# A change to a kernel

A Trainium2 kernel in raw Bass. Each change is traced through the code before it is run; then its result is given, and at the end why.

## The inputs

From the reference program:

~~~python
D_MODEL = 1024
BATCH = 1
SEQ = 128
DEPTH = 1
DEC_BATCH = 1
DEC_SEQ = 128
PAST_LEN = 128
GRID_W = 64
POOL_WIDTH = 512
POOL_GROUPS = 4
POOL_GROUP_DIM = POOL_WIDTH // POOL_GROUPS
POOL_WINDOWS = (2, 4, 8, 16)
RWKV_WIDTH = 512
RWKV_HEAD_SIZE = 64
RWKV_HEADS = RWKV_WIDTH // RWKV_HEAD_SIZE
DECAY_LORA = 64
AAA_LORA = 64
GATE_LORA = 128
N_EXPERTS = 32
TOP_K = 4
D_FF = 1024
SWIGLU_ALPHA = 1.702
SWIGLU_LIMIT = 7.0
RMS_EPS = 1e-6
GN_EPS = 1e-5 * RWKV_HEAD_SIZE
N_MOD = 6
OFF_R = POOL_WIDTH
OFF_MERGE = OFF_R + 3 * RWKV_WIDTH + 2 * DECAY_LORA + 2 * AAA_LORA + GATE_LORA
IN_COLS = OFF_MERGE + 2 * D_MODEL
SHIFT_COLS = OFF_MERGE - OFF_R
kernel_name = "pool_birwkv7_moe_prefix_dit"
~~~

The reference program's inputs, by name, type and shape:

~~~text
x_prompt: float32 [1, 128, 1024]
x_sample: float32 [1, 128, 1024]
state_fwd: float32 [1, 1, 8, 64, 64]
state_bwd: float32 [1, 1, 8, 64, 64]
c: float32 [1, 1024]
c_ctx: float32 [1024]
w_mod: float32 [1, 1024, 6144]
b_mod: float32 [1, 6144]
norm_mix_w: float32 [1, 1024]
w_in: float32 [1, 1024, 4480]
b_merge: float32 [1, 2048]
pool_w: float32 [1, 4, 128, 128]
pool_scale: float32 [1, 512]
w_pool_out: float32 [1, 512, 1024]
shift_mu: float32 [1, 1920]
decay_w0: float32 [1, 2, 512]
decay_w2: float32 [1, 2, 64, 512]
iclr_a0: float32 [1, 2, 512]
iclr_a2: float32 [1, 2, 64, 512]
gate_w2: float32 [1, 128, 512]
k_k: float32 [1, 512]
k_a: float32 [1, 512]
r_k: float32 [1, 8, 64]
ln_x_w: float32 [1, 512]
ln_x_b: float32 [1, 512]
w_rwkv_out: float32 [1, 512, 1024]
w_o: float32 [1, 1024, 1024]
norm_ffn_w: float32 [1, 1024]
router_w: float32 [1, 1024, 32]
router_b: float32 [1, 32]
expert_w_gu: float32 [1, 32, 1024, 2048]
expert_b_gu: float32 [1, 32, 2048]
expert_w_down: float32 [1, 32, 1024, 1024]
expert_b_down: float32 [1, 32, 1024]
norm_final_w: float32 [1024]
~~~

## The kernel

This version passes the check below. Parts that the changes do not touch are left out, as marked.

~~~python
import concourse.bass as bass
from concourse import mybir
from contextlib import ExitStack
F32 = mybir.dt.float32
I32 = mybir.dt.int32
U32 = mybir.dt.uint32
ALU = mybir.AluOpType
ACT = mybir.ActivationFunctionType
AX = mybir.AxisListType
P = 128
D = 1024
T = 128
NS = 2
# ... lines 14 to 24 left out
NE = 32
FF = 1024
SLOTS = 64
EXTRA = 16
ITEMS = NE + EXTRA + 1
# ... lines 30 to 45 left out
def front_chunks():
    out, at = [], {}
    def add(kind, i, slot):
# ... lines 49 to 67 left out
    for i in range(8):
        add("A", i, i)
    for n, k in enumerate((("R", 6), ("R", 7), ("B", 0), ("R", 2), ("B", 1), ("B", 2), ("R", 3), ("B", 3), ("B", 4), ("R", 0),
                           ("B", 5), ("B", 6), ("R", 1), ("B", 7), ("B", 8), ("R", 4), ("B", 9), ("B", 10), ("R", 5), ("B", 11),
                           ("B", 12))):
        add(k[0], k[1], n % FRING)
    for i in range(2):
        add("P", i, i)
    for i in range(13, 16):
        add("B", i, i - 8)
    for i, slot in enumerate((2, 3, 4, 5, 6, 7, 6, 7)):
        add("M", i, slot)
    add("PO", 0, 6)
    add("PO", 1, 7)
    add("RO", 0, 10)
    for i, slot in enumerate((0, 1, 4, 5)):
        add("WO", i, slot)
    add("RO", 1, 8)
# ... lines 86 to 96 left out
def trunk_kernel(nc, A, O, scratch):
    ctx = ExitStack()
    sems = {}
    def S(name):
        if name not in sems:
            sems[name] = ctx.enter_context(nc.semaphore(name))
        return sems[name]
# ... lines 104 to 107 left out
    ones = sb("ones", [P, P])
    upp = sb("upp", [P, P])
    mqr = sb("mqr", [P, 2, 2, P])
# ... lines 111 to 119 left out
    eidx = sb("eidx", [P, P])
# ... lines 121 to 141 left out
    stat = sb("stat", [P, 8])
# ... lines 143 to 197 left out
    x2t = bt[:].rearrange("p d s c t -> p (d s c t)").rearrange("p (s c) -> p s c", s=NS)
# ... lines 199 to 201 left out
    scale2 = area[:, 1024:3072].rearrange("p (s c) -> p s c", s=NS)
    shift2 = [area[:, 3072:4096], pr[:, 8:12, :].rearrange("p m t -> p (m t)")]
# ... lines 204 to 226 left out
    top8 = sb("top8", [P, NS, 8])
# ... lines 228 to 234 left out
    rank = sb("rank", [P, NS, NE])
# ... lines 236 to 239 left out
    cnt = sb("cnt", [NE, 8])
    fl = sb("fl", [NE, 3])
    posc = sb("posc", [NE, 3])
    oh16 = sb("oh16", [NE, 3, EXTRA])
    e16 = sb("e16", [NE, 2, EXTRA])
    item = sb("item", [1, ITEMS + 1], I32)
    base = sb("base", [P, ITEMS])
    fstat = sb("fstat", [P, 4])
    banks = [ctx.enter_context(nc.psum_tensor(f"bank{i}", [P, 512], F32)) for i in range(8)]
# ... lines 249 to 261 left out
    AFTER = {n: i + 1 for names in (
        ("prmT", "xnT", "prbT", "pcnt", "gate0", "gate1", "s0", "norm", "inorm", "vt0", "vt1", "rk", "pooled", "mixed"),
        ("grow", "mean", "var", "istd", "shift", "shiftb", "logits", "rank", "pos", "list")) for i, n in enumerate(names)}
    IDENT, MASKS, LISTS = 1, 2, 3
    block = ctx.enter_context(nc.Block())
    @block.sync
    def _(sp):
# ... lines 269 to 348 left out
        def expert(it, e):
            for u in range(NU):
                sp.wait_ge(S("chunk_used"), it * NU + (u + 1 - NU))
                expert_unit(e, u)
        with sp.Fori(1, NE - 1) as it:
            expert(it, it)
        sp.wait_ge(S("items_ready"), 1)
        n_items = sp.value_load(item[0:1, ITEMS:ITEMS + 1], min_val=NE, max_val=NE + EXTRA)
        with sp.Fori(NE - 1, n_items) as it:
            expert(it, sp.value_load(item[0:1, bass.ds(it, 1)], min_val=0, max_val=NE - 1))
        sp.wait_ge(S("stored"), 96)
    @block.gpsimd
    def _(pool):
        g = nc.gpsimd
        n = [0]
        def step(ins):
            n[0] += 1
            ins.then_inc(S("pool_step"), 1)
            pool.wait_ge(S("pool_step"), n[0])
        def signal(ins, name, count):
            ins.then_inc(S(name), 1)
            pool.wait_ge(S(name), count)
        def keep(dst, src, pattern, op, fill, b=0, cm=1):
            step(g.affine_select(out=dst, in_=src, compare_op=op, fill=fill, base=b, pattern=pattern,
                                 channel_multiplier=cm))
        def build_spread():
            step(g.memset(spread[:], 0.0))
            for q in range(NT):
                ins = g.affine_select(out=spread[:].rearrange("p (h c) -> p h c", h=2), in_=spread[:].rearrange("p (h c) -> p h c", h=2),
                                      compare_op=ALU.not_equal, fill=1.0, base=-32 * q, pattern=[[-1, 2], [0, HS]], channel_multiplier=1)
                if q < NT - 1:
                    step(ins)
            signal(ins, "spread_ready", 1)
        step(g.memset(ident[:], 0.0))
        step(g.memset(ones[:], 1.0))
        keep(ident[:], ident[:], [[-1, P]], ALU.not_equal, 1.0)
        step(g.memset(epsr[:], RMS_EPS))
        step(g.memset(epsg[:], GN_EPS))
        step(g.memset(cpad[:], 0.0))
        signal(g.memset(rowlo[:], 0.0), "consts_ready", IDENT)
        keep(upp[:], ones[:], [[1, P]], ALU.is_gt, 0.0, cm=-1)
        keep(mqr[:, 0, 0, :], ones[:], [[1, P]], ALU.is_gt, 0.0, cm=-1)
        keep(mqr[:, 0, 1, :], ones[:], [[1, P]], ALU.is_ge, 0.0, cm=-1)
        keep(mqr[:, 1, 0, :], ones[:], [[-1, P]], ALU.is_gt, 0.0)
        keep(mqr[:, 1, 1, :], ones[:], [[-1, P]], ALU.is_ge, 0.0)
        step(g.memset(rowlo[0:HS, :], 1.0))
        step(g.memset(hsum[:], 0.0))
        for h in range(2):
            r = slice(h * HS, (h + 1) * HS)
            step(g.memset(hsum[r, h:h + 1], 1.0))
        step(g.memset(bones[:], 0.0))
        step(g.memset(bmean[:], 0.0))
        for h in range(2):
            step(g.memset(bones[h * HS:(h + 1) * HS, h * HS:(h + 1) * HS], 1.0))
            step(g.memset(bmean[h * HS:(h + 1) * HS, h * HS:(h + 1) * HS], 1.0 / HS))
# ... lines 404 to 410 stand in the diff
        step(g.iota(iotai[:], [[0, P]], base=0, channel_multiplier=1))
        step(g.tensor_copy(eidx[:], iotai[:]))
        step(g.tensor_copy(iota3[:], iota2[:, 0:3]))
        step(g.iota(item[:, 0:NE], [[1, NE]], base=0, channel_multiplier=0))
        step(g.memset(item[:, NE:ITEMS + 1], 0))
        signal(g.tensor_scalar(thr3[:], iota2[:, 0:3], float(SLOTS), float(SLOTS), ALU.mult, ALU.add), "consts_ready", LISTS)
        pool.wait_ge(S("pu_mm"), 2)
        signal(g.memset(ring[:, 0:2, :], 0.0), "yz_ready", 1)
        def bonus(j):
            src = (bt, kt_)[j]
            for d in range(2):
                g.tensor_tensor(bfin[:, d, :, :], src[:, d, 0, :, :], fin[:, d, :].unsqueeze(2).to_broadcast([P, NT, T]),
                                ALU.mult).then_inc(S("bf_ready"), 1)
        pool.wait_ge(S("front_mm"), AFTER["rk"])
        pool.wait_ge(S("fin_ready"), 1)
        pool.wait_ge(S("scan_ops_ready"), 1)
        bonus(0)
        pool.wait_ge(S("bk_done"), 2)
        bonus(1)
        pool.wait_ge(S("merge_mm"), 8)
        signal(g.memset(ring[:, 4:6, :], 0.0), "yz_ready", 2)
        pool.wait_ge(S("grow_ready"), 1)
        pool.dma_start(scratch.rearrange("g s (k p) -> (g s k) p", p=P), grow).then_inc(S("gates_out"), 16)
        pool.wait_ge(S("gates_out"), 16)
        pool.wait_ge(S("x6_mm"), 2)
        step(g.memset(s0p, 0.0))
        for h in range(2):
            r = slice(h * HS, (h + 1) * HS)
            signal(g.tensor_copy(s0p[r, :, h, :], s0t[r, :, :]), "s0p_ready", h + 1)
        pool.wait_ge(S("y_mm"), 2)
        for s in range(NS):
            pool.dma_start(gbc[:, s, :], scratch[0, s:s + 1, :].to_broadcast([P, D])).then_inc(S("gbc_in"), 16)
        for s in range(NS):
            pool.dma_start(scale2[:, s, :], scratch[2, s:s + 1, :].to_broadcast([P, D])).then_inc(S("mod_in"), 16)
        for s in range(NS):
            pool.dma_start(shift2[s], scratch[3, s:s + 1, :].to_broadcast([P, D])).then_inc(S("mod_in"), 16)
        pool.wait_ge(S("yn_ready"), 1)
        signal(g.memset(zero, 0.0), "zero_ready", 1)
        for r in range(4):
# ... lines 450 to 456 stand in the diff
        pool.dma_start(wbuf, A["norm_final_w"].rearrange("(a n) -> a n", a=1).to_broadcast([P, D])).then_inc(S("wfin_in"), 16)
    @block.tensor
    def _(pe):
        mm = nc.tensor.matmul
        tr = nc.tensor.transpose
        pe.wait_ge(S("consts_ready"), IDENT)
        pe.wait_ge(S("rows_a_in"), 96)
        tr(banks[0][:, 0:96], rows_a[:], ident[0:96, 0:96]).then_inc(S("front_mm"), 1)
        for s in range(NS):
            pe.wait_ge(S("xn_ready"), s + 1)
            for k in range(KT):
                b = banks[1 + k // 2]
                last = tr(b[:, (k % 2) * TT + s * T:(k % 2) * TT + (s + 1) * T], xn[:, s, k * P:(k + 1) * P], ident[:])
        last.then_inc(S("front_mm"), 1)
        def mod_rows(kind, b, out, done):
            r = b % MC
            arrived(pe, AT[kind, b])
            w = ring_in(AT[kind, b])
            for k in range(2):
                for j in range(MG):
                    last = mm(out[32 * j:32 * (j + 1), :], cpad[:, 2 * r + k, :], w[:, k, j * MW:(j + 1) * MW],
                              start=(r + k == 0), stop=(r == MC - 1 and k == 1))
            last.then_inc(S(done), 1)
        def mod_turn(rows, out, done):
            for h in range(2):
                last = tr(out[:, h * P:(h + 1) * P], rows[:, h * P:(h + 1) * P], ident[:])
            last.then_inc(S(done), 1)
        pe.wait_ge(S("cpad_ready"), 1)
        for g in range(2):
            for r in range(MC):
                mod_rows("A", MC * g + r, banks[MODA_BANK[g]][:, 0:TT], "moda_mm")
                if g and r < MC - 1:
                    if r == 0:
                        pe.wait_ge(S("consts_ready"), MASKS)
                    mm(banks[6][:, :], ones[:], mqr[:].rearrange("p d k t -> p (d k t)"), start=True, stop=True)
# ... lines 492 to 515 left out
        pe.wait_ge(S("consts_ready"), MASKS)
        pe.wait_ge(S("mrow_ready"), 2)
        for _ in range(2):
            mm(banks[5][:, :], ones[:], mqr[:].rearrange("p d k t -> p (d k t)"), start=True, stop=True)
        mm(banks[5][:, :], ones[:], pband[:].rearrange("p g t -> p (g t)"), start=True, stop=True).then_inc(S("front_mm"), 1)
# ... lines 521 to 861 left out
        def grow_turn():
            pe.wait_ge(S("gcol_ready"), 1)
            pe.wait_ge(S("bk_ready"), 4)
            tr(banks[6][0:64, 0:P], gcol[:].rearrange("p g s k -> p (g s k)"), ident[:]).then_inc(S("late_mm"), 1)
# ... lines 866 to 900 left out
        last.then_inc(S("late_mm"), 1)
# ... lines 902 to 917 left out
        last.then_inc(S("late_mm"), 1)
# ... lines 919 to 924 left out
        last.then_inc(S("late_mm"), 1)
# ... lines 926 to 930 left out
        last.then_inc(S("late_mm"), 1)
        branch("RO", kk, "rout_mm", range(KT))
        pe.wait_ge(S("shift_ready"), 1)
        mm(banks[7][:, NE:NE + NS * NE], ones[0:NE, :], lg[0:NE, :, :].rearrange("p s e -> p (s e)"), start=True, stop=True).then_inc(S("late_mm"), 1)
        def x1_turn(c):
            for s in range(NS):
                pe.wait_ge(S("wo_used"), 2 * c + s + 1)
                for k in (2 * c, 2 * c + 1):
                    last = tr(banks[XT[2 * (c % 2) + k % 2]][:, s * T:(s + 1) * T], x[:, s, k * P:(k + 1) * P], ident[:])
            last.then_inc(S("x1t_mm"), 1)
        def logits(c):
            pe.wait_ge(S("x1a_ready"), c + 1)
            pe.wait_ge(S("x1d_ready"), c + 1)
            for k in (2 * c, 2 * c + 1):
                for s in range(NS):
                    last = mm(banks[4 + s][:, 0:NE], hnT[:, k, s * T:(s + 1) * T], rws[:, s, k, :], start=(k == 0), stop=(k == KT - 1))
            return last
        def zero_sums(j):
            mm(banks[j][:, :], zero, mqr[:].rearrange("p d k t -> p (d k t)"), start=True, stop=True)
        pe.wait_ge(S("rout_used"), KT)
        for c in range(4):
            arrived(pe, AT["WO", c])
            for s in range(NS):
                n = 2 * c + s
                if n >= 2:
                    pe.wait_ge(S("wo_used"), n - 1)
                for k in range(KT):
# ... lines 958 to 976 stand in the diff
        for s in range(NS):
            last = mm(banks[7][0:NE, 64:65], sel[:, s, :], ones[:, 0:1], start=(s == 0), stop=(s == 1))
        last.then_inc(S("late_mm"), 1)
        def gather():
            for s in range(NS):
                for h in range(2):
                    last = mm(banks[6][h * SLOTS:(h + 1) * SLOTS, :], p2[:, s, 0:SLOTS], x2t[:, s, h * 512:(h + 1) * 512],
                              start=(s == 0), stop=(s == NS - 1))
            last.then_inc(S("gathered"), 1)
        def gather_turn():
            for jj in range(2):
                for i in range(2):
# ... lines 989 to 1016 stand in the diff
                for h in range(2):
# ... lines 1018 to 1030 stand in the diff
            pe.wait_ge(S("pw_ready"), it + 1)
            for s in range(NS):
                last = tr(banks[7][:, s * T:(s + 1) * T], pw[:, s, :], ident[:])
            last.then_inc(S("pwt_done"), 1)
            pe.wait_ge(S("g_ready"), it + 1)
            for h in range(2):
                q = slice(h * NE, (h + 1) * NE)
                last = mm(G[h * SLOTS:(h + 1) * SLOTS, :], sele[q, :], bdn[q, :], start=True, stop=False)
            last.then_inc(S("sele_used"), 1)
            pe.wait_ge(S("act_ready"), it + 1)
            for i in range(4):
                last = tr(L[:, i * P:(i + 1) * P], act_[:, i::4], ident[:])
            last.then_inc(S("actT_done"), 1)
            pe.wait_ge(S("sel_ready"), it + 2)
            gather()
            pe.wait_ge(S("actT_ready"), it + 1)
            for u in range(DN_UNITS):
                j = 2 * (GU_UNITS + u)
                pe.wait_ge(S(f"slot{j}_full"), it * 16 + 16 * (FRONT_USES[j] + 1))
                w = ring[:, j:j + 2, :].rearrange("p g (i n) -> p (g i) n", i=2)
                for i in range(4):
                    for h in range(2):
                        last = mm(G[h * SLOTS:(h + 1) * SLOTS, :], actT[:, i, u, :], w[:, i, h * 512:(h + 1) * 512],
                                  start=False, stop=(u == DN_UNITS - 1 and i == 3))
                last.then_inc(S("chunk_used"), 1)
            pe.wait_ge(S("xgt_ready"), it + 2)
            gather_turn()
            pe.wait_ge(S("pwt_ready"), it + 1)
            pe.wait_ge(S("ysb_ready"), it + 1)
            for s in range(NS):
                for h in range(2):
                    r = slice(h * SLOTS, (h + 1) * SLOTS)
                    last = mm(banks[2 * s + h][:, :], pwt[r, s, :], ysb[r, :], start=False, stop=True, skip_group_check=True)
                last.then_inc(S(("scattered_ctx", "scattered_lat")[s]), 1)
# ... lines 1065 to 1071 stand in the diff
        with pe.Fori(NE - 1, n_items) as it:
            expert(it)
    @block.scalar
    def _(act):
        af = nc.scalar.activation
        act.wait_ge(S("x_in"), 32)
        act.wait_ge(S("consts_ready"), IDENT)
        for s in range(NS):
            af(junk[:, s, :], x[:, s, :], ACT.Square, accum_out=stat[:, s:s + 1]).then_inc(S("sq_done"), 1)
        act.wait_ge(S("sq_done"), 2)
        af(stat[:, 2:4], stat[:, 0:2], ACT.Sqrt, bias=epsr[:], scale=1.0 / D).then_inc(S("rms1_ready"), 1)
        act.wait_ge(S("prm_ready"), 1)
        af(csig[:].rearrange("p s k -> p (s k)"), prm[:, 0:16], ACT.Sigmoid).then_inc(S("csig_ready"), 1)
        for g in range(2):
            act.wait_ge(S("moda_mm"), MC * (g + 1))
            af(mrow_a[:, g, :], banks[MODA_BANK[g]][:, 0:TT], ACT.Copy).then_inc(S("mrow_ready"), 1)
        act.wait_ge(S("front_mm"), AFTER["xnT"])
        act.wait_ge(S("moda_ready"), 1)
        for k in range(4):
            for s in range(NS):
                o = (k % 2) * TT + s * T
                last = af(hnT[:, k, s * T:(s + 1) * T], banks[1 + k // 2][:, o:o + T], ACT.Identity,
                          bias=moda[:, 0, k, s:s + 1], scale=moda[:, 1, k, s:s + 1])
            last.then_inc(S("hna_ready"), 1)
        def raw_out(n):
            act.wait_ge(S("proj_done"), n + 1)
# ... lines 1098 to 1261 left out
        z_out(0, 1)
        u_out(0, 0)
        u_out(0, 1)
        z_out(1, 0)
        z_out(1, 1)
        act.wait_ge(S("state_mm"), 1)
        act.wait_ge(S("leaf_ready"), 2)
        for h in range(2):
            r = slice(h * HS, (h + 1) * HS)
            for dd in range(2):
                last = af(so[r, dd * NT:(dd + 1) * NT, :], banks[2 + dd][r, :].rearrange("p (q k) -> p q k", q=NT)[:, :, r], ACT.Copy)
        last.then_inc(S("state_copied"), 1)
        u_out(1, 0)
        u_out(1, 1)
        act.wait_ge(S("state_copied"), 1)
        for dd in range(2):
            for h in range(2):
                act.dma_start(O[2 + dd][0, 0].rearrange("(q h) v k -> h v q k", h=2)[h],
                              so[h * HS:(h + 1) * HS, dd * NT:(dd + 1) * NT, :]).then_inc(S("stored"), 16)
        act.wait_ge(S("late_mm"), AFTER["var"])
        act.wait_ge(S("y_evac"), 2)
        af(hst, banks[5][:, 0:TT], ACT.Sqrt, bias=epsg[:], scale=1.0 / HS).then_inc(S("gstd_ready"), 1)
        def x1_out(c):
            act.wait_ge(S("x1t_mm"), c + 1)
            af(hnT[:, 2 * c, :], banks[XT[2 * (c % 2)]][:, 0:TT], ACT.Copy).then_inc(S("x1a_ready"), 1)
        for n in range(8):
# ... lines 1288 to 1294 stand in the diff
        af(stat[:, 6:8], stat[:, 4:6], ACT.Sqrt, bias=epsr[:], scale=1.0 / D).then_inc(S("rms2_ready"), 1)
        act.wait_ge(S("top_ready"), 1)
        for s in range(NS):
            last = af(tw[:, s, :], top8[:, s, 0:4], ACT.Exp, bias=fstat[:, s:s + 1])
        last.then_inc(S("exp_ready"), 1)
        def gathered_out(n):
            act.wait_ge(S("gathered"), n)
            af(xgt, banks[6][:, :], ACT.Copy).then_inc(S("xgt_ready"), 1)
        def gather_turn_out(n):
            act.wait_ge(S("xgT_done"), n)
            af(xg.rearrange("p k h s -> p (k h s)"), banks[6][:, :], ACT.Copy).then_inc(S("xg_ready"), 1)
        gathered_out(1)
        gather_turn_out(1)
        def expert(it):
            act.wait_ge(S("g_ready"), it + 1)
            af(sgb, gsb, ACT.Sigmoid, scale=ALPHA).then_inc(S("sg_ready"), 1)
            act.wait_ge(S("pwt_done"), it + 1)
            af(pwt.rearrange("p s t -> p (s t)"), banks[7][:, 0:TT], ACT.Copy).then_inc(S("pwt_ready"), 1)
            gathered_out(it + 2)
            act.wait_ge(S("chunk_used"), it * NU + NU)
            af(ysb, banks[4][:, :], ACT.Copy).then_inc(S("ysb_ready"), 1)
            gather_turn_out(it + 2)
        with act.Fori(0, NE - 1) as it:
            expert(it)
        act.wait_ge(S("items_ready"), 1)
        n_items = act.value_load(item[0:1, ITEMS:ITEMS + 1], min_val=NE, max_val=NE + EXTRA)
        with act.Fori(NE - 1, n_items) as it:
            expert(it)
        for s in range(NS):
            act.wait_ge(S("res_ready"), s + 1)
            af(hnT[:, 4 * s:4 * s + 4, :].rearrange("p k t -> p (k t)"), x[:, s, :], ACT.Square, accum_out=fstat[:, s:s + 1]).then_inc(S("sq_done"), 1)
            act.wait_ge(S("sq_done"), 11 + s)
            af(fstat[:, 2 + s:3 + s], fstat[:, s:s + 1], ACT.Sqrt, bias=epsr[:], scale=1.0 / D).then_inc(S("rms3_ready"), 1)
# ... lines 1328 to 1331 left out
    def _(dve):
        v = nc.vector
        MUL, ADD, SUB = ALU.mult, ALU.add, ALU.subtract
        n = [0]
        def step(ins):
            n[0] += 1
            ins.then_inc(S("dve_step"), 1)
        def sync():
            dve.wait_ge(S("dve_step"), n[0])
        def own(ins):
            step(ins)
            sync()
        def last_of(name, count):
            dve.wait_ge(S(name), count)
# ... lines 1346 to 1352 left out
        own(v.reciprocal(stat[:, 0:2], stat[:, 2:4]))
        for s in range(NS):
            v.tensor_scalar(xn[:, s, :], x[:, s, :], stat[:, s:s + 1], None, MUL).then_inc(S("xn_ready"), 1)
        last_of("prm_ready", 1)
# ... lines 1357 to 1359 left out
        own(v.tensor_tensor(par2[:], par4[:, 0:2], par4[:, 2:4], ADD))
# ... lines 1361 to 1364 left out
        step(v.tensor_scalar(mu[:, 0, :], m15, -1.0, 1.0, MUL, ADD))
# ... lines 1366 to 1369 left out
        v.tensor_scalar(kam[:], prb[:, 31:35], -1.0, 1.0, MUL, ADD).then_inc(S("prb_ready"), 1)
        dve.wait_ge(S("modat_mm"), 2)
        for g in range(2):
            step(v.tensor_tensor(moda[:, g, :, :].rearrange("p (j h) s -> p h j s", h=2),
                                 banks[6][:, g * MW:(g + 1) * MW].rearrange("p (h j s) -> p h j s", h=2, j=MG)[:, :, :, 0:NS],
                                 prm[:, 16 + KT * g:16 + KT * (g + 1)].rearrange("p (j h) -> p h j", h=2).unsqueeze(3).to_broadcast([P, 2, MG, NS]), ADD))
        sync()
        v.scalar_tensor_tensor(moda[:, 1, :, :], moda[:, 1, :, :], 1.0, col(prm[:, 64:72], NS), ADD, MUL).then_inc(S("moda_ready"), 1)
        last_of("moda_ready", 1)
        dve.wait_ge(S("front_mm"), AFTER["xnT"])
        for k in range(4, KT):
            for s in range(NS):
                o = (k % 2) * TT + s * T
                last = v.tensor_scalar(hnT[:, k, s * T:(s + 1) * T], banks[1 + k // 2][:, o:o + T], moda[:, 1, k, s:s + 1],
                                       moda[:, 0, k, s:s + 1], MUL, ADD)
            last.then_inc(S("hnd_ready"), 1)
        dve.wait_ge(S("consts_ready"), MASKS)
        step(v.tensor_scalar(tri[:, 0, 0:T], mqr[:, 0, 0, :], rowlo[:], None, SUB))
        step(v.tensor_scalar(tri[:, 0, T:T + 1], ones[:, 0:1], rowlo[:], None, SUB))
        step(v.tensor_scalar(tri[:, 1, T:T + 1], rowlo[:], -1.0, None, ADD))
        v.tensor_scalar(tri[:, 1, 0:T], mqr[:, 1, 1, :], rowlo[:], -1.0, ADD, ADD).then_inc(S("tri_ready"), 1)
# ... lines 1391 to 1393 left out
        own(v.reciprocal(cbuf, banks[5][:, :]))
        own(v.tensor_tensor(pbf, pbf, cbuf, MUL))
        v.tensor_tensor(pband[:], pband[:], bc(ident[:], 4), SUB).then_inc(S("pband_ready"), 1)
        last_of("prb_ready", 1)
        sync()
        def mix(n):
# ... lines 1400 to 1404 left out
            def add(dst, src, j):
                return v.scalar_tensor_tensor(dst, src, mu[:, j, ct:ct + 1], dst, MUL, ADD)
            og, rg = o_[:, T:TT].rearrange("p (r c) -> p r c", c=GRID_W), r_[:, T:TT].rearrange("p (r c) -> p r c", c=GRID_W)
            step(add(o_[:, 1:T], r_[:, 0:T - 1], 1))
            own(add(og[:, :, 1:], rg[:, :, :-1], 3))
            step(add(o_[:, 0:T - 1], r_[:, 1:T], 2))
            own(add(og[:, :, :-1], rg[:, :, 1:], 4))
            own(add(og[:, 1:, :], rg[:, :-1, :], 5))
            add(og[:, :-1, :], rg[:, 1:, :], 6).then_inc(S("mix_done"), 1)
        def scan_ops(s):
# ... lines 1415 to 1425 left out
            last_of("scan_ops_ready", s + 1)
        for t in range(3):
            mix(t)
        for i in range(4):
            dve.wait_ge(S("z_done"), i % 2 + 1)
            v.tensor_tensor(sig[:, i // 2, i % 2, :], banks[4 + i][:, :], w0row[:, i // 2, :], ADD).then_inc(S("zb_ready"), 1)
        for t in range(3, 7):
            mix(t)
        last_of("mix_done", 7)
# ... lines 1435 to 1440 left out
        for d in range(2):
            for q in range(NT):
                step(v.tensor_scalar(kd[:, d, q, :], aa[:, d, q, :], prb[:, 31 + q:32 + q], kam[:, q:q + 1], MUL, ADD))
# ... lines 1444 to 1449 left out
        v.reciprocal(hst, hst).then_inc(S("inorm_ready"), 1)
# ... lines 1451 to 1458 left out
        last_of("mix_done", 11)
        last_of("kk_ready", 1)
# ... lines 1461 to 1469 left out
        v.tensor_copy(tick[:], ones[:, 0:1]).then_inc(S("fin_ready"), 1)
        for t in range(12, 15):
            mix(t)
        last_of("mix_done", RTILES)
        for i in range(4):
            dve.wait_ge(S("umat_mm"), i + 1)
            dve.wait_ge(S("cum_done"), 8)
            for h in range(2):
                v.tensor_tensor(Um[:, 8 * i + 4 * h:8 * i + 4 * h + 4, :], banks[U_BANK[i][h]][:].rearrange("p (i t) -> p i t", i=4),
                                bc(upp[:], 4), MUL).then_inc(S("umat_ev"), 1)
        sync()
        own(v.tensor_tensor(raw[:], kd[:, 0, :, :], kd[:, 1, :, :], ADD))
# ... lines 1482 to 1485 left out
        last_of("umat_ev", 8)
# ... lines 1487 to 1517 left out
            last = v.transpose(YTm[r, :, r].rearrange("p m c -> p c m"), Yn[r, :, :])
            if b < 3:
                step(last)
        last.then_inc(S("leaf_ready"), 1)
        dve.wait_ge(S("fill_used"), 8)
        own(v.tensor_tensor(modb[:].rearrange("p g k s -> p (g k) s"), modt[:].rearrange("p g k s -> p (g k) s"),
                            col(prm[:, 32:64], NS), ADD))
        step(v.scalar_tensor_tensor(modb[:, 2, :, :], modb[:, 2, :, :], 1.0, col(prm[:, 72:80], NS), ADD, MUL))
        sync()
        for gi, m in enumerate((0, 3, 2, 1)):
            last = v.tensor_copy(gcol[:, gi, :, :], modb[:, m, :, :].rearrange("p k s -> p s k"))
            if gi < 3:
                step(last)
        last.then_inc(S("gcol_ready"), 1)
        last_of("leaf_ready", 2)
        def y5_out(n):
            dve.wait_ge(S("x5_mm"), n + 1)
            for a in range(2):
                r, c = slice(a * HS + 32, (a + 1) * HS), slice(a * HS, a * HS + 32)
                last = v.tensor_scalar(Ym[r, 4 * n:4 * n + 4, c], banks[4 + n % 2][r, 0:TT].rearrange("p (q t) -> p q t", q=NT)[:, :, 0:32], -1.0, None, MUL)
                if a == 0:
                    step(last)
            last.then_inc(S("y5_ev"), 1)
        def kq_out(s, d):
            n = 2 * s + d
            dve.wait_ge(S("kq_mm"), 3 * n + 1)
# ... lines 1544 to 1549 stand in the diff
                    v.tensor_tensor(kqm(s, d)[:, h, 2 * p:2 * p + 2, :, :].rearrange("p q k t -> p q (k t)"),
                                    banks[4 + 2 * p + h][:].rearrange("p (q c) -> p q c", q=2),
                                    bc(mqr[:, d, :, :].rearrange("p k t -> p (k t)"), 2), MUL).then_inc(S("kq_ev"), 1)
        def y_out(s):
            dve.wait_ge(S("y_mm"), s + 1)
            v.tensor_tensor(kk[:, :, s * T:(s + 1) * T], banks[0][:].rearrange("p (q t) -> p q t", q=NT),
                            corr[:, :, s * T:(s + 1) * T], ADD).then_inc(S("y_evac"), 1)
        y5_out(0)
        y5_out(1)
        dve.wait_ge(S("late_mm"), AFTER["grow"])
        v.tensor_copy(grow, banks[6][0:64, 0:P]).then_inc(S("grow_ready"), 1)
        for i in range(2, 8):
# ... lines 1562 to 1572 stand in the diff
        def pair(ap, j):
            return ap[:, 2 * j:2 * j + 2, :].rearrange("p c t -> p (c t)")
        for j in range(2):
            step(v.tensor_tensor(pair(kk, j), pair(kk, j), banks[(4, 6)[j]][:, :], SUB))
        sync()
        v.tensor_tensor(raw[:], kk[:], kk[:], MUL).then_inc(S("ysq_ready"), 1)
        dve.wait_ge(S("gstd_ready"), 1)
        v.reciprocal(hst, hst).then_inc(S("istd_ready"), 1)
        def merge_pool(m):
            dve.wait_ge(S("pout_mm"), m + 1)
            v.tensor_tensor(ms[:, m, :], merge[:, m, :], banks[m % 4][:, 0:TT], MUL).then_inc(S("pout_used"), 1)
        for m in range(4):
            merge_pool(m)
        dve.wait_ge(S("late_mm"), AFTER["istd"])
        for q in range(NT):
            step(v.tensor_tensor(kk[:, q, :], kk[:, q, :], banks[4 + q][:, 0:TT], MUL))
        sync()
        for q in range(NT):
            step(v.tensor_scalar(kk[:, q, :], kk[:, q, :], prb[:, 39 + q:40 + q], prb[:, 43 + q:44 + q], MUL, ADD))
        sync()
        v.tensor_tensor(kk[:], kk[:], gate[:], MUL).then_inc(S("yn_ready"), 1)
        for m in range(4, KT):
            merge_pool(m)
        dve.wait_ge(S("late_mm"), AFTER["shift"])
        own(v.tensor_scalar(cnt[:, 4:4 + NS], banks[7][0:NE, 0:NS], rtb[:, 0:1], None, ADD))
        for s in range(NS):
            last = v.tensor_scalar(lg[0:NE, s, :], ident[0:NE, 0:NE], cnt[:, 4 + s:5 + s], None, MUL)
            if s == 0:
                step(last)
        last.then_inc(S("shift_ready"), 1)
        for s in range(NS):
            last = v.tensor_tensor(rws[:, s, :, :], rtw[:], modb[:, 2, :, s].unsqueeze(2).to_broadcast([P, KT, NE]), MUL)
            if s == 0:
                step(last)
        last.then_inc(S("rws_ready"), 1)
        last_of("yn_ready", 1)
        last_of("pout_used", KT)
        for m in range(KT):
            dve.wait_ge(S("rout_mm"), m + 1)
            own(v.tensor_tensor(gate[:, m % 4, :], merge[:, KT + m, :], banks[m % 4][:, 0:TT], MUL))
            v.tensor_tensor(ms[:, m, :], ms[:, m, :], gate[:, m % 4, :], ADD).then_inc(S("rout_used"), 1)
        dve.wait_ge(S("late_mm"), AFTER["shiftb"])
        step(v.tensor_copy(cst, banks[7][:, NE:NE + NS * NE].rearrange("p (s e) -> p s e", s=NS)))
        def x1_out(c):
            dve.wait_ge(S("x1t_mm"), c + 1)
            v.tensor_copy(hnT[:, 2 * c + 1, :], banks[XT[2 * (c % 2) + 1]][:, 0:TT]).then_inc(S("x1d_ready"), 1)
        dve.wait_ge(S("gbc_in"), 32)
        for c in range(4):
            for s in range(NS):
                i = 2 * c + s
                dve.wait_ge(S("wo_mm"), i + 1)
# ... lines 1624 to 1647 stand in the diff
            last.then_inc(S("sel_ready"), 1)
        def expert_row(e):
            v.tensor_copy(sele, quad[:, bass.ds(e, 1)].to_broadcast([P, SLOTS])).then_inc(S("sele_ready"), 1)
        dve.wait_ge(S("late_mm"), AFTER["logits"])
        for s in range(NS):
            step(v.scalar_tensor_tensor(lg[:, s, :], banks[4 + s][:, 0:NE], stat[:, 4 + s:5 + s], cst[:, s, :], MUL, ADD))
        sync()
# ... lines 1655 to 1661 stand in the diff
        own(v.tensor_copy(idxf[:], idx8[:]))
        dve.wait_ge(S("consts_ready"), LISTS)
        def over_choices(ap):
            return ap.unsqueeze(3).to_broadcast([P, NS, 4, NE])
        iot = iota2[:, 0:NE].unsqueeze(1).unsqueeze(1).to_broadcast([P, NS, 4, NE])
# ... lines 1667 to 1679 stand in the diff
        dve.wait_ge(S("late_mm"), AFTER["pos"])
        own(v.tensor_copy(cnt[:, 2:3], banks[7][0:NE, 65:66]))
        own(v.tensor_scalar(posc[:], iota3[0:NE, :], cnt[:, 2:3], None, ADD))
        for c in range(3):
            own(v.tensor_scalar(oh16[:, c, :], iota2[0:NE, 0:EXTRA], posc[:, c:c + 1], fl[:, c:c + 1], ALU.is_equal, MUL))
        step(v.tensor_tensor(e16[:, 0, :], oh16[:, 0, :], oh16[:, 1, :], ADD))
        own(v.scalar_tensor_tensor(e16[:, 1, :], oh16[:, 1, :], 2.0, oh16[:, 0, :], MUL, ADD))
        step(v.tensor_tensor(e16[:, 0, :], e16[:, 0, :], oh16[:, 2, :], ADD))
        own(v.scalar_tensor_tensor(e16[:, 1, :], oh16[:, 2, :], 3.0, e16[:, 1, :], MUL, ADD))
        v.tensor_scalar(e16[:, 1, :], e16[:, 1, :], float(SLOTS), None, MUL).then_inc(S("e16_ready"), 1)
        dve.wait_ge(S("exp_ready"), 1)
        own(v.reduce_sum(fstat[:, 2:4], tw[:], axis=AX.X))
        own(v.reciprocal(fstat[:, 2:4], fstat[:, 2:4]))
        own(v.tensor_tensor(twn[:], tw[:], fstat[:, 2:4].unsqueeze(2).to_broadcast([P, NS, 4]), MUL))
        own(v.tensor_tensor(cw4, oh4, over_choices(twn[:]), MUL))
# ... lines 1695 to 1701 stand in the diff
        n_items = dve.value_load(item[0:1, ITEMS:ITEMS + 1], min_val=NE, max_val=NE + EXTRA)
        with dve.Fori(0, n_items) as it:
            e = dve.value_load(item[0:1, bass.ds(it, 1)], min_val=0, max_val=NE - 1)
            nxt = dve.value_load(item[0:1, bass.ds(it + 1, 1)], min_val=0, max_val=NE - 1)
            dve.wait_ge(S("sel_ready"), it + 1)
            for s in range(NS):
                last = v.tensor_scalar(pw[:, s, :], p2[:, s, :], comb[:, s, bass.ds(e, 1)], None, MUL)
            last.then_inc(S("pw_ready"), 1)
            dve.wait_ge(S("pw_ready"), it + 1)
            dve.wait_ge(S("gathered"), it + 1)
            choose(it + 1, nxt)
            dve.wait_ge(S("g_mm"), it + 1)
            v.tensor_scalar(gsb, banks[4][:, :], LIMIT, None, ALU.min).then_inc(S("g_ready"), 1)
            dve.wait_ge(S("g_ready"), it + 1)
            dve.wait_ge(S("sg_ready"), it + 1)
            v.tensor_tensor(sgb, gsb, sgb, MUL).then_inc(S("gl_done"), 1)
            dve.wait_ge(S("chunk_used"), it * NU + GU_UNITS)
            v.tensor_scalar(lcb, banks[5][:, :], LIMIT, -LIMIT, ALU.min, ALU.max).then_inc(S("lin_done"), 1)
            dve.wait_ge(S("lin_done"), it + 1)
            dve.wait_ge(S("gl_done"), it + 1)
            v.scalar_tensor_tensor(act_, lcb, 1.0, sgb, ADD, MUL).then_inc(S("act_ready"), 1)
            dve.wait_ge(S("actT_done"), it + 1)
            v.tensor_copy(actT.rearrange("p j h s -> p (j h s)"), banks[5][:, :]).then_inc(S("actT_ready"), 1)
            dve.wait_ge(S("sele_used"), it + 1)
            expert_row(nxt)
        dve.wait_ge(S("gbc_in"), 64)
        dve.wait_ge(S("wfin_in"), 16)
        for s in range(NS):
            dve.wait_ge(S(("scattered_ctx", "scattered_lat")[s]), n_items)
            for h in range(2):
                cs = slice(512 * h, 512 * h + 512)
                step(v.tensor_tensor(gbc[:, s, cs], gbc[:, s, cs], banks[2 * s + h][:, :], MUL))
            sync()
            v.tensor_tensor(x[:, s, :], x[:, s, :], gbc[:, s, :], ADD).then_inc(S("res_ready"), 1)
        for s in range(NS):
            dve.wait_ge(S("rms3_ready"), s + 1)
            own(v.reciprocal(fstat[:, 2 + s:3 + s], fstat[:, 2 + s:3 + s]))
            last_of("res_ready", s + 1)
            v.scalar_tensor_tensor(x[:, s, :], x[:, s, :], fstat[:, 2 + s:3 + s], wbuf, MUL, MUL).then_inc(S("out_ready"), 1)
# ... lines 1741 to 1762 left out
~~~

## The check

Each version is built for the chip and then run in the instruction-level simulator with its race detector on. The run must end, and the outputs must be finite and agree with the reference within bounds. A version can fail by a data race, a semaphore race, a deadlock, NaN or inf, wrong values, a read of memory that it has not written, or a refusal by the build. The simulator fills memory that was never written with NaN and refuses most reads of bytes that still belong to an earlier tile. The race detector takes semaphore waits and drains, with what follows from them, as order. Queue order serves between TensorE's matmuls and transposes, except in the row-tile case below; on another engine it does not order a compute instruction's write after an earlier compute instruction's read, whatever the distance. It also counts as data races, when nothing orders them, two engines on one PSUM bank and 32-partition quadrant, reads included; two matmuls from different row tiles of one tiling mode into one bank and quadrant; and two Pool instructions in which different Q7 cores both read or both write the same 16 partitions, the cores being counted from each operand's start partition. A wait on an engine's compute instruction covers its earlier compute instructions. Most reads of SBUF or PSUM bytes last written under another tensor's name are refused, padding included.

## Change 1, to the kernel above

~~~diff
--- before.py
+++ after.py
@@ -404,7 +404,7 @@
         for i, w in enumerate(WINDOWS):
             keep(pband[:, i, :], ones[:], [[-1, P]], ALU.is_ge, 0.0, b=w // 2)
             keep(pband[:, i, :], pband[:, i, :], [[1, P]], ALU.is_gt, 0.0, b=w // 2, cm=-1)
-        signal(g.memset(base[:], 0.0), "consts_ready", MASKS)
+        signal(g.memset(base[:], 1.0), "consts_ready", MASKS)
         build_spread()
         step(g.iota(iotai[:], [[0, 2], [1, SLOTS]], base=0, channel_multiplier=0))
         step(g.tensor_copy(iota2[:], iotai[:]))
@@ -450,7 +450,9 @@
             pool.dma_start(bgu[r * NE:(r + 1) * NE, :], A["expert_b_gu"][0][:, r * 512:(r + 1) * 512]).then_inc(S("bgu_in"), 16)
         for r in range(2):
             pool.dma_start(bdn[r * NE:(r + 1) * NE, :], A["expert_b_down"][0][:, r * 512:(r + 1) * 512]).then_inc(S("bdn_in"), 16)
-        pool.wait_ge(S("wo_used"), 8)
+        pool.wait_ge(S("r2_ready"), 1)
+        step(g.tensor_scalar(x2t[:, 1, :], x2t[:, 1, :], stat[:, 5:6], None, ALU.mult))
+        g.tensor_tensor(x2t[:, 1, :], x2t[:, 1, :], shift2[1], ALU.add).then_inc(S("x2_ready"), 1)
         for s in range(NS):
             pool.dma_start(gbc[:, s, :], scratch[1, s:s + 1, :].to_broadcast([P, D])).then_inc(S("gbc_in"), 16)
         pool.wait_ge(S("x2_ready"), 2)
@@ -958,19 +960,17 @@
                     last = mm(banks[n % 2][:, 0:256], ms[:, k, s * T:(s + 1) * T], ring_in(AT["WO", c])[:, k, :],
                               start=(k == 0), stop=(k == KT - 1))
                 last.then_inc(S("wo_mm"), 1)
+                if c and s == 0:
+                    x1_turn(c - 1)
             if c == 1:
                 pe.wait_ge(S("rws_ready"), 1)
             if c:
-                x1_turn(c - 1)
-            if c >= 2:
-                logits(c - 2)
+                logits(c - 1)
         x1_turn(3)
-        logits(2)
+        logits(3).then_inc(S("late_mm"), 1)
         pe.wait_ge(S("zero_ready"), 1)
-        zero_sums(0)
-        logits(3).then_inc(S("late_mm"), 1)
-        zero_sums(1)
-        zero_sums(2)
+        for j in range(3):
+            zero_sums(j)
         pe.wait_ge(S("sel_done"), 1)
         mm(banks[6][:, 0:2 * NE], upp[:], sel[:].rearrange("p s e -> p (s e)"), start=True, stop=True)
         mm(banks[6][:, NE:2 * NE], ones[:], sel[:, 0, :], start=False, stop=True, skip_group_check=True)
@@ -989,28 +989,30 @@
                     c = 2 * jj + i
                     last = tr(banks[6][:, c * P:(c + 1) * P], xgt[:, 2 * P * jj + i:2 * P * (jj + 1):2], ident[:])
             last.then_inc(S("xgT_done"), 1)
-        pe.wait_ge(S("extra_ready"), 1)
-        mm(banks[7][0:NE, 65:66], upp[0:NE, 0:NE], cnt[:, 1:2], start=True, stop=True)
-        mm(banks[7][:, 66:67], ones[0:NE, :], cnt[:, 1:2], start=True, stop=True).then_inc(S("late_mm"), 1)
-        pe.wait_ge(S("x2_ready"), 2)
-        pe.wait_ge(S("sel_ready"), 1)
-        gather()
-        pe.wait_ge(S("e16_ready"), 1)
-        mm(banks[7][:, 96:96 + EXTRA], eidx[0:NE, :], e16[:, 0, :], start=True, stop=True)
-        mm(banks[7][:, 128:128 + EXTRA], ones[0:NE, :], e16[:, 1, :], start=True, stop=True).then_inc(S("late_mm"), 1)
-        zero_sums(3)
         G, L = banks[4], banks[5]
-        pe.wait_ge(S("xgt_ready"), 1)
-        gather_turn()
         def up_bias(b, r):
             for h in range(2):
                 q = slice((r + h) * NE, (r + h + 1) * NE)
                 mm(b[h * SLOTS:(h + 1) * SLOTS, :], sele[q, :], bgu[q, :], start=True, stop=False)
+        mm(banks[7][:, 256:512], ones[:], mqr[:, 0, :, :].rearrange("p k t -> p (k t)"), start=True, stop=True)
+        pe.wait_ge(S("x2_ready"), 2)
+        pe.wait_ge(S("sel_ready"), 1)
+        gather()
+        pe.wait_ge(S("extra_ready"), 1)
+        mm(banks[7][0:NE, 65:66], upp[0:NE, 0:NE], cnt[:, 1:2], start=True, stop=True)
+        mm(banks[7][:, 66:67], ones[0:NE, :], cnt[:, 1:2], start=True, stop=True).then_inc(S("late_mm"), 1)
         pe.wait_ge(S("bgu_in"), 64)
         pe.wait_ge(S("bdn_in"), 32)
         pe.wait_ge(S("sele_ready"), 1)
         up_bias(L, 2)
         up_bias(G, 0)
+        pe.wait_ge(S("xgt_ready"), 1)
+        gather_turn()
+        zero_sums(3)
+        def list_mm():
+            pe.wait_ge(S("e16_ready"), 1)
+            mm(banks[7][:, 96:96 + EXTRA], eidx[0:NE, :], e16[:, 0, :], start=True, stop=True)
+            mm(banks[7][:, 128:128 + EXTRA], ones[0:NE, :], e16[:, 1, :], start=True, stop=True).then_inc(S("late_mm"), 1)
         def up_part(u, b, o):
             w = ring[:, 2 * u:2 * u + 2, :]
             for i in range(2):
@@ -1018,13 +1020,15 @@
                     last = mm(b[h * SLOTS:(h + 1) * SLOTS, :], xg[:, 2 * (u % 2) + i, u // 2, :], w[:, i, o + h * 512:o + (h + 1) * 512],
                               start=False, stop=(u == GU_UNITS - 1 and i == 1))
             return last
-        def expert(it):
+        def expert(it, first=False):
             pe.wait_ge(S("xg_ready"), it + 1)
             for u in range(GU_UNITS):
                 pe.wait_ge(S(f"slot{2 * u}_full"), it * 16 + 16 * (FRONT_USES[2 * u] + 1))
                 last = up_part(u, G, 0)
                 if u < 2:
                     up_part(u, L, FF).then_inc(S("chunk_used"), 1)
+                    if first and u == 0:
+                        list_mm()
             last.then_inc(S("g_mm"), 1)
             for u in range(2, GU_UNITS):
                 up_part(u, L, FF).then_inc(S("chunk_used"), 1)
@@ -1065,7 +1069,8 @@
             pe.wait_ge(S("sele_ready"), it + 2)
             up_bias(L, 2)
             up_bias(G, 0)
-        with pe.Fori(0, NE - 1) as it:
+        expert(0, first=True)
+        with pe.Fori(1, NE - 1) as it:
             expert(it)
         pe.wait_ge(S("items_ready"), 1)
         n_items = pe.value_load(item[0:1, ITEMS:ITEMS + 1], min_val=NE, max_val=NE + EXTRA)
@@ -1288,7 +1293,7 @@
             c, s = n // 2, n % 2
             act.wait_ge(S("wo_used"), n + 1)
             af(sqj[n], x[:, s, 256 * c:256 * (c + 1)], ACT.Square, accum_out=sqp[:, s, c:c + 1]).then_inc(S("sq_done"), 1)
-            if c and s:
+            if c and s == 0:
                 x1_out(c - 1)
         x1_out(3)
         act.wait_ge(S("sqsum_ready"), 1)
@@ -1544,6 +1549,8 @@
             for h in range(2):
                 v.tensor_tensor(qbm(s)[:, d, h, :, :], banks[2 + h][:].rearrange("p (q t) -> p q t", q=NT), bc(mqr[:, d, 1, :], NT),
                                 MUL).then_inc(S("kq_ev"), 1)
+        def kq_state_out(s, d):
+            n = 2 * s + d
             for p in range(2):
                 dve.wait_ge(S("kq_mm"), 3 * n + p + 2)
                 for h in range(2):
@@ -1562,11 +1569,15 @@
             y5_out(i)
         dve.wait_ge(S("merge_mm"), 16)
         kq_out(0, 0)
+        kq_state_out(0, 0)
         kq_out(0, 1)
+        kq_state_out(0, 1)
         dve.wait_ge(S("m6_mm"), 4)
         kq_out(1, 0)
+        kq_state_out(1, 0)
         kq_out(1, 1)
         y_out(0)
+        kq_state_out(1, 1)
         y_out(1)
         last_of("y_evac", 2)
         dve.wait_ge(S("late_mm"), AFTER["mean"])
@@ -1624,24 +1635,24 @@
                 cs = slice(256 * c, 256 * c + 256)
                 own(v.tensor_tensor(corr[:, i % 4, :], banks[i % 2][:, 0:256], gbc[:, s, cs], MUL))
                 v.tensor_tensor(x[:, s, cs], x[:, s, cs], corr[:, i % 4, :], ADD).then_inc(S("wo_used"), 1)
+                if c and s == 0:
+                    x1_out(c - 1)
             if c == 0:
                 dve.wait_ge(S("mod_in"), 64)
-            if c:
-                x1_out(c - 1)
             if c < 3:
                 last_of("wo_used", 2 * c + 2)
                 for s in range(NS):
                     step(v.tensor_tensor(x2t[:, s, cs], x[:, s, cs], scale2[:, s, cs], MUL))
         x1_out(3)
-        last_of("wo_used", 8)
-        for s in range(NS):
-            step(v.tensor_tensor(x2t[:, s, cs], x[:, s, cs], scale2[:, s, cs], MUL))
         dve.wait_ge(S("sq_done"), 10)
         v.reduce_sum(stat[:, 4:6], sqp, axis=AX.X).then_inc(S("sqsum_ready"), 1)
+        last_of("wo_used", 8)
+        for s in range(NS):
+            step(v.tensor_tensor(x2t[:, s, cs], x[:, s, cs], scale2[:, s, cs], MUL))
         dve.wait_ge(S("rms2_ready"), 1)
-        own(v.reciprocal(stat[:, 4:6], stat[:, 6:8]))
-        def x2_out(s):
-            v.scalar_tensor_tensor(x2t[:, s, :], x2t[:, s, :], stat[:, 4 + s:5 + s], shift2[s], MUL, ADD).then_inc(S("x2_ready"), 1)
+        sync()
+        v.reciprocal(stat[:, 4:6], stat[:, 6:8]).then_inc(S("r2_ready"), 1)
+        last_of("r2_ready", 1)
         def choose(n, e):
             for s in range(NS):
                 last = v.tensor_scalar(p2[:, s, :], iota2[:], base[:, bass.ds(n, 1)], rank[:, s, bass.ds(e, 1)], ADD, ALU.is_equal)
@@ -1655,7 +1666,6 @@
         for s in range(NS):
             step(v.max(top8[:, s, :], lg[:, s, :]))
         sync()
-        v.tensor_scalar(fstat[:, 0:2], top8[:, :, 0], -1.0, None, MUL).then_inc(S("top_ready"), 1)
         for s in range(NS):
             step(v.max_index(idx8[:, s, :], top8[:, s, :], lg[:, s, :]))
         sync()
@@ -1667,13 +1677,12 @@
         own(v.tensor_tensor(oh4, iot, over_choices(idxf[:, :, 0:4]), ALU.is_equal))
         v.reduce_sum(sel[:], oh4.rearrange("p s j e -> p s e j"), axis=AX.X).then_inc(S("sel_done"), 1)
         last_of("sel_done", 1)
-        x2_out(0)
+        v.scalar_tensor_tensor(x2t[:, 0, :], x2t[:, 0, :], stat[:, 4:5], shift2[0], MUL, ADD).then_inc(S("x2_ready"), 1)
         dve.wait_ge(S("late_mm"), AFTER["rank"])
         own(v.scalar_tensor_tensor(rank[:], banks[6][:, 0:2 * NE].rearrange("p (s e) -> p s e", s=NS), 1.0, sel[:], ADD, MUL))
-        own(v.tensor_scalar(rank[:], rank[:], -1.0, None, ADD))
         choose(0, 0)
-        x2_out(1)
         expert_row(0)
+        v.tensor_scalar(fstat[:, 0:2], top8[:, :, 0], -1.0, None, MUL).then_inc(S("top_ready"), 1)
         own(v.tensor_copy(cnt[:, 0:1], banks[7][0:NE, 64:65]))
         own(v.tensor_scalar(fl[:], thr3[0:NE, :], cnt[:, 0:1], None, ALU.is_lt))
         v.reduce_sum(cnt[:, 1:2], fl[:], axis=AX.X).then_inc(S("extra_ready"), 1)
@@ -1695,7 +1704,7 @@
         v.reduce_sum(comb[:], cw4.rearrange("p s j e -> p s e j"), axis=AX.X).then_inc(S("comb_ready"), 1)
         dve.wait_ge(S("late_mm"), AFTER["list"])
         step(v.tensor_copy(item[0:1, NE:NE + EXTRA], banks[7][0:1, 96:96 + EXTRA]))
-        step(v.tensor_copy(base[:, NE:NE + EXTRA], banks[7][:, 128:128 + EXTRA]))
+        step(v.tensor_scalar(base[:, NE:NE + EXTRA], banks[7][:, 128:128 + EXTRA], 1.0, None, ADD))
         own(v.tensor_scalar(item[0:1, ITEMS:ITEMS + 1], banks[7][0:1, 66:67], float(NE), None, ADD))
         v.tensor_copy(tick[:], ones[:, 0:1]).then_inc(S("items_ready"), 1)
         dve.wait_ge(S("items_ready"), 1)
~~~

### Trace

1. Hunks in order.
- Pool: `base` is memset to 1.0 instead of 0.0.
- Pool: the wait on `wo_used` 8 becomes a wait on `r2_ready` 1. Pool now scales and shifts `x2t[:, 1, :]` and increments `x2_ready`.
- PE: `x1_turn(c - 1)` moves inside the s loop and `logits(c - 1)` runs a trip earlier. `zero_sums(0..2)` follow `logits(3)`.
- PE: a new matmul writes `banks[7][:, 256:512]`. `gather()` comes first, then the pos matmuls, `up_bias`, `gather_turn`, `zero_sums(3)`. The list matmuls become `list_mm`.
- PE: `expert(0, first=True)` is peeled, calling `list_mm` after u = 0; the loop starts at 1.
- ACT: `x1_out(c - 1)` runs at s == 0.
- DVE: `kq_out` is split, and `y_out(0)` moves before `kq_state_out(1, 1)`.
- DVE: `x1_out` moves, the last `x2t` scaling follows `reduce_sum`, and the reciprocal increments `r2_ready`.
- DVE: `top_ready` moves after `expert_row(0)`, the `-1.0` on `rank` goes, the `x2t[:, 1]` op goes, and the extra `base` columns get +1.

2. `base` and `rank`. The old test was `iota + base == (r+1)*sel - 1`; the new is `iota + base + 1 == (r+1)*sel`. These are equal for selected tokens. For an unselected token the right side is 0 and the left is at least 1, so there is no match. The extra columns get +1, and column 48 keeps the memset 1.0. `choose(0, 0)` reads `rank` after the remaining `own`. The arithmetic is unchanged.

3. Pool on `x2t[:, 1, :]`. All operands are SBUF, start at partition 0, and `step` separates the two instructions. DVE's `sync()` before the reciprocal covers the stepped `x2t` scalings, and `r2_ready` follows it, so `x2t` and `stat[:, 5:6]` are written before Pool reads. DVE's own op writes the s = 0 half, disjoint bytes. `x2_ready` gets one increment from each engine, and both waiters ask for 2. `shift2[1]` arrived under `mod_in` 64, which DVE waited for before `r2_ready`.

4. Removed `pool.wait_ge(S("wo_used"), 8)`. Can the second `gbc` DMA overwrite what DVE still reads? DVE runs `last_of("wo_used", 8)` before the reciprocal, so `r2_ready` implies it.

5. `stat[:, 4:6]`. `reduce_sum` writes it, ACT's Sqrt reads it after `sqsum_ready`, and DVE overwrites it after `rms2_ready` 1. `last_of("r2_ready", 1)` orders DVE's later reads.

6. The WO loop by hand, c = 1. PE issues WO n = 2 (needs `wo_used` 1), then `x1_turn(0)` (needs `wo_used` 1 and 2), then n = 3 (needs 2), then `logits(0)` (needs `x1a_ready` 1 and `x1d_ready` 1). DVE at i = 2 needs `wo_mm` 3, gives `wo_used` 3, and `x1_out(0)` needs `x1t_mm` 1, already issued. ACT at n = 2 needs `wo_used` 3, then `x1t_mm` 1. At c = 3, `x1_turn(2)` rewrites the banks of turn 0 after `logits(0)` and `logits(1)` waited for the copies out; `x1_turn(3)` follows `logits(2)`. No cycle forms and the XT reuse is ordered. The values of `XT` are left out. `zero_sums(0..2)` come after `logits(3)`, which waited `x1a_ready` 4 and `x1d_ready` 4, and `x1_turn(3)` waited `wo_used` 8 for banks 0 and 1.

7. `late_mm` counts: logits 7, rank 8, pos 9, list 10. The increments stay in that order on PE, with list now inside `expert(0)`. `list_mm` needs `e16_ready`. DVE reaches that after `late_mm` 9, which needs `extra_ready`, and PE's earlier `gather()` needs `x2_ready` 2 and `sel_ready` 1. DVE issues those two before `extra_ready` without needing PE past rank. ACT waits `top_ready` before `gathered_out(1)`; DVE gives it straight after `expert_row(0)`. `xg_ready` 1 therefore arrives, and DVE's wait on `late_mm` 10 is met. No deadlock here.

8. The new matmul. PE's order is now:
- `mm(banks[7][0:NE, 64:65], sel, ones[:, 0:1])` twice, the last incrementing `late_mm` to 8;
- `mm(banks[7][:, 256:512], ones[:], mqr[:, 0, :, :]...)`, with no wait before it and no increment on it;
- `pe.wait_ge(S("x2_ready"), 2)`, `pe.wait_ge(S("sel_ready"), 1)`, `gather()`.

The shapes are legal: 128×128 stationary, 256 moving columns, inside one bank. It writes all four quadrants of bank 7. Its `start=True` clears bits and not data, and the column 64 group is already complete, so the count value survives.

9. Who else touches bank 7 then? DVE runs `dve.wait_ge(S("late_mm"), AFTER["rank"])`, the `rank` op, `choose(0, 0)`, `expert_row(0)`, the `top_ready` op, and then `own(v.tensor_copy(cnt[:, 0:1], banks[7][0:NE, 64:65]))`. That read is bank 7, partitions 0 to 31, quadrant 0, the same quadrant the new matmul writes. The Trainium skill, "PSUM — Partial Sum Buffer", states that two engines on one bank and quadrant collide even at disjoint columns.

10. Is the matmul ordered before the read? A wait on an engine's compute instruction covers its earlier compute instructions. `late_mm` 8 belongs to the instruction just ahead of the new matmul, so it does not cover it. The printed DVE lines between that wait and the `cnt` copy hold only `own` waits on `dve_step`; `choose` and `expert_row` contain no wait. The next PE increments are `gathered` 1 and `late_mm` 9, and DVE waits on neither before the copy. Earlier DVE waits come through `late_mm` 7, `consts_ready` and ACT's chain, all ahead of this matmul.

11. Is the read ordered before the matmul? PE's last waits ahead of it are `zero_ready` and `sel_done`, both earlier than the read. `extra_ready`, which follows the read, is now waited on only after `gather()`. In the old code the next bank 7 write sat behind `pe.wait_ge(S("extra_ready"), 1)`; the new write stands ahead of that wait. PE's later wait on `sel_ready` orders only what comes after it. Neither direction is ordered: a PE write and a DVE read on bank 7, quadrant 0.

12. Remaining bank 7 traffic. The pos matmuls follow `extra_ready`, and DVE reads column 65 after `late_mm` 9. `list_mm` follows `e16_ready`, which is after that read. The `pw` transposes wait `pw_ready` 1, issued after DVE's reads of columns 66, 96 and 128 and their `own`.

13. Banks 4, 5, 6. `up_bias` follows `sele_ready` 1, later than DVE's logits reads and their `sync()`. `gather()` overwrites bank 6 after `sel_ready` 1, which follows the `rank` read. `gather_turn` waits `xgt_ready` 1. `zero_sums(3)` runs before the first scatter in queue order.

14. `y_out(0)` ahead of `kq_state_out(1, 1)`. This stalls if `y_mm` 1 needs the last four `kq_ev` increments; their order is unchanged. It also writes `kk[:, :, 0:T]` earlier. The PE lines that decide this and the definition of `kqm` are left out.

15. Weighing. The unordered pair in steps 9 to 11 holds on every schedule, since the detector counts only waits and drains, with what follows from them, and all the lines between are printed. In time the matmul would probably finish before DVE arrives, so the values might be right, but the bank rule is about order. Step 14 would come earlier but rests on unseen lines and shows no fault. The forecast is a data race on bank 7, quadrant 0, between the new matmul and the `cnt[:, 0:1]` copy.

Verdict before the run: it fails with a data race (chance of passing: 10 in 100).

### Result

The version failed with a data race.

~~~text
PsumBankConflict: PSUM bank conflict (core 0): DVE READ(bank7) and the earlier PE WRITE(bank7) both use PSUM bank 7, partitions 0-31, and nothing orders them: the earlier instruction is PE instruction #1306 and engine DVE is only synchronized with PE instructions through #1305.
Prior Instruction I-2129 :  PE Matmult out=[dt.float32@bank7_set+256:[[512, 128], [1, 256]]] in=[dt.float32@mqr_set:[[512, 128], [1, 256]], dt.float32@ones_set:[[128, 128], [1, 128]]] start_tensor_calc=True stop_tensor_calc=True tile_size=(128, 128) tile_position=(0, 0) 
Current Instruction I-3604 : DVE TensorCopy out=[dt.float32@cnt_set:[[8, 32], [1, 1]]] in=[dt.float32@bank7_set+64:[[512, 32], [1, 1]]]  update:S[dve_step]++1
~~~

## Trying a fix

Steps 8 to 11 found this fault. The message's PE #1306 (I-2129, `bank7_set+256`) is the new matmul, #1305 the `late_mm` 8 increment, and I-3604 the `cnt[:, 0:1]` copy at `bank7_set+64`. Bank 3 removes the shared bank without adding a wait.

~~~diff
--- before.py
+++ after.py
@@ -995,5 +995,5 @@
                 q = slice((r + h) * NE, (r + h + 1) * NE)
                 mm(b[h * SLOTS:(h + 1) * SLOTS, :], sele[q, :], bgu[q, :], start=True, stop=False)
-        mm(banks[7][:, 256:512], ones[:], mqr[:, 0, :, :].rearrange("p k t -> p (k t)"), start=True, stop=True)
+        mm(banks[3][:, 0:256], ones[:], mqr[:, 0, :, :].rearrange("p k t -> p (k t)"), start=True, stop=True)
         pe.wait_ge(S("x2_ready"), 2)
         pe.wait_ge(S("sel_ready"), 1)
~~~

Earlier bank 3 readers are covered by `rout_used`, `x1a_ready` 4, `x1d_ready` 4 and `sel_done`; afterwards DVE and ACT leave bank 3 alone until the end. `zero_sums(3)` follows in PE order and overwrites all 512 columns, so the filler leaves no value. No count or wait changes. The remaining risk is a second fault past #1306, in the peeled `expert(0)` or `list_mm`; the traced waits there look sound. Chance of passing: 87 in 100.

The patched version passed the check.

The run confirms that no unordered pair remains on bank 7 and that no second fault was hidden behind it; the patched version was not run on a chip. The patch cures the fault. It adds no wait and keeps the matmul with its shape and place; only its output changes, from bank 7, columns 256 to 511, to bank 3, columns 0 to 255. No other printed line needs the same repair.

## Why change 1 failed

The Trainium skill, "PSUM — Partial Sum Buffer", gives the deciding rule: two engines on one bank and quadrant must be ordered, even at disjoint columns. DVE's wait ahead of its read is the one on `late_mm` 8.

On a chip an overlap in time would raise `PSUM_COLLISION` and could corrupt the count. Five DVE instructions lie between the wait and the read, so whether the two overlap is not settled (not run).

The trace in hindsight. Steps 9 to 11 decided it. Step 7 is false in "DVE issues those two": of `x2_ready` 2, DVE gives one increment and Pool the other, as step 3 had stated; the no-deadlock finding stands. Step 14 rested on left-out PE lines and `kqm`, step 6 on the left-out `XT`. The patched version keeps both reorderings and passed, which settles them for the simulator. Step 15's "would probably finish before DVE arrives" was a guess, not run.

To carry over. When a matmul is added into unused columns of a PSUM bank, list the other engines' accesses to that bank and quadrant, and check for each that its engine first waits, directly or through another engine, for that matmul or a later PE compute instruction or explicit drain, or that PE waits for the access in the same way. An increment on the instruction just before it does not cover it.
